# A change to a kernel

A Trainium2 kernel in Tile. Each change is traced through the code before it is run; then its result is given, and at the end why.

## The inputs

From the reference program:

~~~python
D_MODEL = 1024
BATCH = 1
SEQ = 1024
DEPTH = 1
N_MIXERS = 2
N_A_LAYERS = (DEPTH + N_MIXERS - 1) // N_MIXERS
N_B_LAYERS = DEPTH // N_MIXERS
A_HEADS = D_MODEL // 128
A_HEAD_DIM = 128
A_V_DIM = 128
Q_RANK = 256
KV_RANK = 256
IDX_HEADS = 8
IDX_DIM = 64
TOPK_MAX = 256
Q_BLOCK = 128
A_IN = Q_RANK + KV_RANK + IDX_DIM + IDX_HEADS
NUM_BUCKETS = 32
MAX_DISTANCE = 128
G_HEADS = 4
G_KD = D_MODEL // 2
G_VD = D_MODEL
G_DK = G_KD // G_HEADS
G_DV = G_VD // G_HEADS
G_RANK = 16
GATE_TAU = 16.0
CHUNK = 64
B_IN = 2 * G_KD + 2 * G_VD + G_RANK
D_FF = 2816
CONV_WIDTH = 3
EPS = 1e-6
kernel_name = "hybrid_dsa_gla_convffn"
_drawn_inputs = setup_inputs
def setup_inputs(seed: int = 0) -> dict:
    key = jax.random.key(seed)
    ks = iter(jax.random.split(key, 40))
    f32 = jnp.float32
    def w(shape, fan_in):
        return jax.random.normal(next(ks), shape, f32) * fan_in ** -0.5
    def gain(shape):
        return 1.0 + 0.05 * jax.random.normal(next(ks), shape, f32)
    def small(shape, s=0.02):
        return s * jax.random.normal(next(ks), shape, f32)
    nA, nB = N_A_LAYERS, N_B_LAYERS
    return {
        "x": jax.random.normal(next(ks), (BATCH, SEQ, D_MODEL), f32),
        "c": jax.random.normal(next(ks), (BATCH, D_MODEL), f32),
        "rel_bias": small((NUM_BUCKETS, A_HEADS), 0.2),
        "a_w_in": w((nA, D_MODEL, A_IN), D_MODEL),
        "a_g_cq": gain((nA, Q_RANK)),
        "a_g_ckv": gain((nA, KV_RANK)),
        "a_w_uq": w((nA, Q_RANK, A_HEADS * A_HEAD_DIM), Q_RANK),
        "a_w_uk": w((nA, A_HEADS, A_HEAD_DIM, KV_RANK), A_HEAD_DIM),
        "a_w_uv": w((nA, A_HEADS, KV_RANK, A_V_DIM), KV_RANK),
        "a_w_qi": w((nA, Q_RANK, IDX_HEADS * IDX_DIM), Q_RANK),
        "a_w_o": w((nA, A_HEADS * A_V_DIM, D_MODEL), A_HEADS * A_V_DIM),
        "b_w_in": w((nB, D_MODEL, B_IN), D_MODEL),
        "b_w_g2": w((nB, G_RANK, G_KD), G_RANK),
        "b_b_g": small((nB, G_KD)),
        "b_g_norm": gain((nB, G_VD)),
        "b_w_o": w((nB, G_VD, D_MODEL), G_VD),
        "ada_w": w((DEPTH, D_MODEL, 6 * D_MODEL), D_MODEL),
        "ada_b": small((DEPTH, 6 * D_MODEL)),
        "g_mix": gain((DEPTH, D_MODEL)),
        "g_ffn": gain((DEPTH, D_MODEL)),
        "f_w_in": w((DEPTH, D_MODEL, 2 * D_FF), D_MODEL),
        "f_conv_w": w((DEPTH, CONV_WIDTH, D_FF), CONV_WIDTH),
        "f_conv_b": small((DEPTH, D_FF)),
        "f_w_out": w((DEPTH, D_FF, D_MODEL), D_FF),
        "g_final": gain((D_MODEL,)),
    }
def setup_inputs(seed=0):
    import zlib
    import numpy as np
    out = dict(_drawn_inputs(seed))
    spreads = {}
    factors = {'rel_bias': 4.442, 'a_g_cq': 4.461, 'a_g_ckv': 3.092, 'g_mix': 3.35, 'f_conv_b': 6.658}
    for name, (base, spread) in spreads.items():
        noise = np.random.default_rng([zlib.crc32(name.encode()), seed]).standard_normal(out[name].shape)
        drawn = base * np.exp(spread * noise) if base else spread * noise
        out[name] = __import__('jax').numpy.asarray(drawn.astype(out[name].dtype))
    for name, factor in factors.items():
        out[name] = (out[name] * factor).astype(out[name].dtype)
    return out
~~~

## The kernel

This version passes the check below. Parts that the changes do not touch are left out, as marked.

~~~python
import heapq
import math
from contextlib import ExitStack
import numpy as np
import concourse.bass as bass
import concourse.tile as tile
from concourse import mybir
F = mybir.dt.float32
R = mybir.dt.float32r
U = mybir.dt.uint32
BF = mybir.dt.bfloat16
AF = mybir.ActivationFunctionType
OP = mybir.AluOpType
T, D, P = 1024, 1024, 128
NT, KD = T // P, D // P
H, HD, RANK = 8, 128, 256
IH, ID = 8, 64
A_IN = 584
NSEL = 256
DFF = 2816
NF = DFF // P
EPS = 1e-6
MASKED = -1.0e30
NEAR = 2 * P
NSLOT = 35
PASSES = 5
FILL_A = 4
FILL_1 = (3, 8, 13, 18, 23, 28)
FILL_2 = (0, 2, 4, 6, 8, 10)
SPLIT = 6
STEPS_D = (0, 2, 4, 6, 8, 10, 12, 14, 16, 18)
STEEP = 2.0 ** 26
TOPK_STEPS = 26
ADA_AT, ADA_STEP = 10, 0.9
ON_ACT = (5, 7)
WO_AT = (24, 32, 38, 41, 44, 46, 48, 49)
I32 = mybir.dt.int32
LATER = (1.5, 3.0, 1.5)
LEAD = 2
D_LAG = 3
APART = 5
END_DVE = {(1, 0), (1, 1), (3, 0), (3, 1), (5, 0), (5, 1), (7, 1)}
END_LATER = (0.6, 1.9, 0.9, 1.4)
LOAD_AT = (3, 3)
FO_AT = (2, 4, 7)
def body(ctx, tc, a):
    nc = tc.nc
    pe, act, dve, pool = nc.tensor, nc.scalar, nc.vector, nc.gpsimd
    const = ctx.enter_context(tc.tile_pool(name="const", bufs=1))
    big_pool = ctx.enter_context(tc.tile_pool(name="big", bufs=2))
    slots = ctx.enter_context(tc.tile_pool(name="slots", bufs=NSLOT))
    dram = ctx.enter_context(tc.tile_pool(name="dram", bufs=1, space=bass.MemoryType.DRAM))
    ctx.enter_context(tc.manual_schedule())
    psum_ctx = ctx.enter_context(ExitStack())
    psum = psum_ctx.enter_context(tc.tile_pool(name="psum", bufs=4, space=bass.MemoryType.PSUM))
    def big(shape, dt, name):
        return big_pool.tile(shape, dt, name=name, tag="big")
    def slot(shape, dt, name):
        return slots.tile(shape, dt, name=name, tag="slot")
    def bank2(name):
        return psum.tile([P, 1024], F, name=name, tag="ps")
    def col(n, name, dt=F):
        return const.tile([P, n], dt, name=name)
    def cyc(n, name, bufs, dt=F):
        return const.tile([P, n], dt, name=name, tag=name, bufs=bufs)
    def split(dst_h, dst_l, src, low):
        act.copy(dst_h, src)
        low.tensor_tensor(dst_l, src, dst_h.bitcast(F), op=OP.subtract)
    def three(out, lh, ll, rh, rl, first, last):
        pe.matmul(out, lh, rh, start=first, stop=False)
        pe.matmul(out, lh, rl, start=False, stop=False)
        pe.matmul(out, ll, rh, start=False, stop=last)
    def pipelined(units, order):
        depth = max(lag for _, lag in order)
        for r in range(len(units) + depth):
            for s, lag in order:
                if 0 <= r - lag < len(units):
                    units[r - lag][s]()
    small = const.tile([P, 8 + 48 + 16 + 4 + 22 * 4 + 6 + 8], F, name="small")
    nc.sync.dma_start(small, a["small"])
    c_t = small[:, 0:8]
    adab = small[:, 8:56]
    gmix = small[:, 56:64]
    gffn = small[:, 64:72]
    gcq = small[:, 72:74]
    gckv = small[:, 74:76]
    convw = small[:, 76:142]
    convb = small[:, 142:164]
    zval = small[:, 164:170]
    iota8 = small[:, 170:178]
    ident = const.tile([P, P], F, name="ident")
    nc.sync.dma_start(ident, a["ident"])
    misc, misc_end = slot([P, 1024], F, "misc"), [0]
    def mis(n, dt=F):
        o = misc_end[0]
        misc_end[0] = o + n
        v = misc[:, o:o + n]
        return v if dt == F else v.bitcast(dt)
    tri = mis(P)
    ones = const.tile([P, P], F, name="ones")
# ... lines 101 to 105 left out
    def ada_load(m, k):
        w = slot([P, 1024], F, f"ada{m}_{k}")
        nc.sync.dma_start(w, a["ada_w"][k * P:(k + 1) * P, m * D:(m + 1) * D])
        return w
    def ada_step(acc, w, k):
        if k == 0:
            dve.tensor_scalar(acc, w, cond[:, 0:1], None, op0=OP.mult)
        else:
            dve.scalar_tensor_tensor(acc, w, cond[:, k:k + 1], acc, op0=OP.mult, op1=OP.add)
    def ada_cols(acc, m, name):
        ps = bank2("adac")
        for k in range(KD):
            pe.matmul(ps[:, k:k + 1], acc[:, k * P:(k + 1) * P], ones[:, 0:1], start=True, stop=True)
        out = col(8, name)
        dve.tensor_tensor(out, ps[:, 0:8], adab[:, m * 8:(m + 1) * 8], op=OP.add)
        return out
    def ada_row(acc, m, name):
        row = slot([P, 1024], F, name)
        nc.sync.dma_start(row, bass.AP(tensor=a["ada_b"].tensor, offset=a["ada_b"].offset + m * D,
                                       ap=[[0, P], [1, D]]))
        ps = bank2("adar")
        for j in range(2):
            pe.matmul(ps[:, j * 512:(j + 1) * 512], ones, acc[:, j * 512:(j + 1) * 512], start=True, stop=True)
        dve.tensor_tensor(row, ps, row, op=OP.add)
        return row
    def ada_all(m):
        acc = slot([P, 1024], F, f"acc{m}")
        for k in range(KD):
            ada_step(acc, ada_load(m, k), k)
        return acc
    ada = {}
    def ada_piece(m, k):
        if k == 0:
            ada[m] = slot([P, 1024], F, f"acc{m}")
        ada_step(ada[m], ada_load(m, k), k)
    def rstd(ss, n, width, name):
        t = cyc(width, name, 4)
        dve.tensor_scalar(t, ss, 1.0 / n, EPS, op0=OP.mult, op1=OP.add)
        r = cyc(width, name + "r", 4)
        pool.tensor_tensor(r, t, mhalf.to_broadcast([P, width]), op=OP.pow)
        return r
    def bc(cols):
        return cols[:, :, None].to_broadcast([P, cols.shape[-1], P])
    def norm(src):
        ss = cyc(1, "ss", 4)
        xn = slot([P, 1024], F, "xn")
        act.activation(xn, src, AF.Square, accum_out=ss)
        rs = rstd(ss, D, 1, "rx")
        dve.tensor_scalar(xn, src, rs, None, op0=OP.mult)
        return xn
    def modulate_t(xn, amul, shift, out_h, out_l, low):
        ps = bank2("xt")
        for k in range(KD):
            pe.transpose(ps[:, k * P:(k + 1) * P], xn[:, k * P:(k + 1) * P], ident)
        t = slot([P, KD, P], F, "ht")
        dve.tensor_tensor(t, ps.rearrange("p (k t) -> p k t", k=KD), bc(amul), op=OP.mult)
        dve.tensor_tensor(t, t, bc(shift), op=OP.add)
        split(out_h, out_l, t, low)
    x_in, xns, hts = {}, {}, {}
    def load_x(t):
        x_in[t] = slot([P, 1024], F, f"x{t}")
        nc.sync.dma_start(x_in[t], a["x"][t * P:(t + 1) * P, :])
    def to_ht(t):
        ps = bank2("xt")
        for k in range(KD):
            pe.transpose(ps[:, k * P:(k + 1) * P], xns[t][:, k * P:(k + 1) * P], ident)
        hts[t] = slot([P, KD, P], R, "h_h"), slot([P, KD, P], R, "h_l")
        split(*hts[t], ps.rearrange("p (k t) -> p k t", k=KD), dve)
# ... lines 174 to 194 left out
    for k in range(KD):
        act.activation(win_h[:, k], win[k], AF.Copy, scale=a_m[:, k:k + 1])
        dve.scalar_tensor_tensor(win_l[:, k], win[k], a_m[:, k:k + 1], win_h[:, k].bitcast(F),
                                 op0=OP.mult, op1=OP.subtract)
    acc_sh = slot([P, 1024], F, "acc0")
    sh_row = slot([P, A_IN], F, "shrow")
    def shift_row():
        sh_m = ada_cols(acc_sh, 0, "sh_m")
        part = slot([P, A_IN], F, "part")
        for k in range(KD):
            if k == 0:
                dve.tensor_scalar(part, win[k], sh_m[:, 0:1], None, op0=OP.mult)
            else:
                dve.scalar_tensor_tensor(part, win[k], sh_m[:, k:k + 1], part, op0=OP.mult, op1=OP.add)
        return part
    def shift_row2(part):
        ps = bank2("shr")
        pe.matmul(ps[:, 0:256], ones, part[:, 0:256], start=True, stop=True)
        pe.matmul(ps[:, 512:840], ones, part[:, 256:584], start=True, stop=True)
        act.copy(sh_row[:, 0:256], ps[:, 0:256])
        act.copy(sh_row[:, 256:584], ps[:, 512:840])
    cq_h, cq_l, ck_h, ck_l = {}, {}, {}, {}
    ki_h = slot([P, 1024], R, "kih")
# ... lines 218 to 222 left out
    def a_mm(t):
        h_h, h_l = hts[t]
        ps_a[t] = ps = bank2("win")
        for o0, c0, n in ((0, 0, 256), (512, 256, 328)):
            for k in range(KD):
                three(ps[:, o0:o0 + n], h_h[:, k], h_l[:, k], win_h[:, k, c0:c0 + n], win_l[:, k, c0:c0 + n],
                      k == 0, k == KD - 1)
    raws = {}
    def a_raw(t):
        ps = ps_a[t]
        raws[t] = raw = slot([P, A_IN], F, "raw")
        if t < 4:
            act.copy(raw[:, 0:256], ps[:, 0:256])
            act.copy(raw[:, 256:584], ps[:, 512:840])
        else:
            dve.tensor_tensor(raw[:, 0:256], ps[:, 0:256], sh_row[:, 0:256], op=OP.add)
            dve.tensor_tensor(raw[:, 256:584], ps[:, 512:840], sh_row[:, 256:584], op=OP.add)
    def a_norm(t):
        raw = raws[t]
        ss = cyc(2, "ss2", 4)
        cn_a[t] = cn = slot([P, 640], F, "cn")
        if t < 4:
            dve.tensor_tensor(raw, raw, sh_row, op=OP.add)
        act.activation(cn[:, 0:256], raw[:, 0:256], AF.Square, accum_out=ss[:, 0:1])
        act.activation(cn[:, 256:512], raw[:, 256:512], AF.Square, accum_out=ss[:, 1:2])
        rs = rstd(ss, RANK, 2, "rc")
        act.copy(cn[:, 512:640].rearrange("p (r j) -> p r j", r=2),
                 raw[:, None, 512:576].to_broadcast([P, 2, ID]))
        dve.tensor_scalar(cn[:, 0:256], raw[:, 0:256], rs[:, 0:1], None, op0=OP.mult)
        dve.tensor_scalar(cn[:, 256:512], raw[:, 256:512], rs[:, 1:2], None, op0=OP.mult)
        wi = cyc(IH, "wi", 2)
        dve.tensor_scalar(wi, raw[:, 576:584], c_w, None, op0=OP.mult)
        dve.scalar_tensor_tensor(w_abs[:, t], wi, -1.0, wi, op0=OP.mult, op1=OP.max)
        dve.tensor_scalar(w_sgn[:, t], wi, 0.0, 2.0, op0=OP.is_ge, op1=OP.mult)
        dve.tensor_scalar(w_sgn[:, t], w_sgn[:, t], -1.0, None, op0=OP.add)
    def a_ct(t):
# ... lines 259 to 264 left out
        for j in range(5):
            pe.transpose(pt[:, j * P:(j + 1) * P], cn[:, j * P:(j + 1) * P], ident)
        cs = slot([P, 4, P], F, "cs")
        for j, g in ((0, gcq), (2, gckv)):
# ... lines 269 to 273 left out
        ts = slice(t * P, (t + 1) * P)
        act.copy(ki_h[:, ts], pt[:, 512:640])
        dve.tensor_tensor(ki_l[:, ts], pt[:, 512:640], ki_h[:, ts].bitcast(F), op=OP.subtract)
    def load_w2(src, c0, name):
        w = slot([P, 2, 512], F, name)
        nc.sync.dma_start(w, src.rearrange("(k p) n -> p k n", p=P)[:, :, c0:c0 + 512])
        wh = slot([P, 2, 512], R, name + "h")
        wl = slot([P, 2, 512], R, name + "l")
        split(wh, wl, w, pool)
        return wh, wl
    w_now = {}
    def prep(key):
        name, g = key
        w_now[key] = load_w2(a[name], g * 512, f"{name}{g}")
    wq = []
    def early():
        wq.extend(load_w2(a["a_w_qi"], 0, "wqi"))
        prep(("w_uv", 0))
        prep(("w_uv", 1))
# ... lines 293 to 295 left out
    def a_in(t):
        if t < NT:
            xns[t] = norm(x_in[t])
# ... lines 299 to 341 left out
    a_raw(6)
    kt = big([P, H, T], F, "kt")
    vv = big([P, NT, H * HD], F, "vv")
    wq_h, wq_l = wq
    def unit_kq(name, g, h, dst, ch, cl, scale):
        wh, wl = w_now[name, g]
        ps = bank2("kp")
        for hf in range(2):
            for k in range(2):
                three(ps[:, hf * 512:(hf + 1) * 512], wh[:, k, h * P:(h + 1) * P], wl[:, k, h * P:(h + 1) * P],
                      ch[hf][:, k], cl[hf][:, k], k == 0, k == 1)
        if scale:
            act.activation(dst, ps, AF.Copy, scale=scale)
        else:
            act.copy(dst, ps)
    def unit_v(g, t):
        wh, wl = w_now["w_uv", g]
        ps = bank2("vp")
        for j in range(2):
            hf, o = divmod(t + j, 4)
            for k in range(2):
                sl = slice(o * P, (o + 1) * P)
                three(ps[:, j * 512:(j + 1) * 512], ck_h[hf][:, k, sl], ck_l[hf][:, k, sl],
                      wh[:, k], wl[:, k], k == 0, k == 1)
        act.copy(vv[:, t:t + 2, g * 512:(g + 1) * 512], ps.rearrange("p (j n) -> p j n", j=2))
    qt = {}
    fill = []
    for t0 in (0, 4):
# ... lines 370 to 372 left out
    for g in range(2):
        for h in range(4):
            fill.append((("w_ukt", g), lambda g=g, h=h: unit_kq("w_ukt", g, h, kt[:, 4 * g + h], ck_h, ck_l, None)))
    for g in range(2):
        for h in range(4):
            fill.append((("w_uq", g), lambda g=g, h=h: unit_kq("w_uq", g, h, qt[4 * g + h], cq_h, cq_l, HD ** -0.5)))
    keys = [("w_uv", 0), ("w_uv", 1), ("w_ukt", 0), ("w_ukt", 1), ("w_uq", 0), ("w_uq", 1)]
    def run_fill():
        key, f = fill.pop(0)
        f()
        i = keys.index(key)
        if all(k != key for k, _ in fill) and i + 3 < len(keys):
            prep(keys[i + 3])
    qi = [slot([P, 1024], R, f"qi{h}") for h in range(IH)]
    def q_idx(hf):
        t0 = 256 if hf == 0 else 0
        for j in range(4):
            ps = bank2("qi")
# ... lines 391 to 395 left out
            v = slice(hf * 512 + t0, hf * 512 + 512)
            act.copy(ta[0:64, v], o[0:64])
            act.copy(tb[64:128, v], o[64:128])
            dve.tensor_tensor(ta[64:128, v], o[0:64], ta[0:64, v].bitcast(F), op=OP.subtract)
            dve.tensor_tensor(tb[0:64, v], o[64:128], tb[64:128, v].bitcast(F), op=OP.subtract)
# ... lines 401 to 404 left out
    ps = bank2("rb")
    pe.matmul(ps[0:H, 0:384], relb, oneh, start=True, stop=True)
    line = slot([H, 384], F, "line")
    act.copy(line, ps[0:H, 0:384])
    skew = dram.tile([H, P, 384], F, name="skew")
    nc.sync.dma_start(skew, line[:, None, :].to_broadcast([H, P, 384]))
# ... lines 411 to 427 left out
    def b_unit(t, h):
        n = (t + 1) * P
        n2 = max(n - 512, 256) if n > 512 else 0
        sc = score[t]
        ps = bank2("ix")
        q = qi[h][:, t * P:(t + 1) * P]
        for c0, w in ((0, min(n, 512)), (512, n2)):
            if w:
                pe.matmul(ps[:, c0:c0 + w], q, ki_h[:, c0:c0 + w], start=True, stop=False)
                pe.matmul(ps[:, c0:c0 + w], q, ki_l[:, c0:c0 + w], start=False, stop=True)
        rl = slot([P, 1024], F, "rl")
        act.activation(rl[:, :n], ps[:, :n], AF.Relu, scale=w_abs[:, t, h:h + 1])
        dve.scalar_tensor_tensor(sc[:, :n], rl[:, :n], w_sgn[:, t, h:h + 1], (sc if h else order)[:, :n],
                                 op0=OP.mult, op1=OP.add)
        if h == IH - 1:
            dve.tensor_tensor(sc[:, t * P:n], sc[:, t * P:n], tri, op=OP.add)
    def b_pair(t):
        score[t] = slot([P, 1024], F, f"score{t}")
        score[t + 1] = slot([P, 1024], F, f"score{t + 1}")
        return [lambda h=h, u=u: b_unit(u, h) for h in range(IH) for u in (t, t + 1)]
    def exact(tiles, thr):
        m = len(tiles)
        b = mis(m, U)
        cand = mis(m, U)
# ... lines 452 to 456 left out
        def count(op, lim):
            for i, t in enumerate(tiles):
                n = (t + 1) * P
                s = lim if isinstance(lim, float) else lim[:, i:i + 1]
                dve.tensor_scalar(eq[:, :n], score[t][:, :n], s, 0.0, op0=op, op1=OP.add,
                                  accum_out=cnt[:, i:i + 1])
        count(OP.is_ge, 0.0)
        dve.tensor_scalar(b.bitcast(I32), cnt, float(NSEL), -1.0, op0=OP.is_ge, op1=OP.add)
# ... lines 465 to 482 left out
    def topk(tiles, passes):
        m = len(tiles)
        small_end.append(misc_end[0])
        misc_end[0] = small_end[0]
# ... lines 487 to 513 left out
        def count(out, share=False):
            if share:
                dve.tensor_scalar(nthr, thr, -1.0, None, op0=OP.mult)
                for i, t in enumerate(tiles):
                    if t in ON_ACT:
                        n = (t + 1) * P
                        jk = slot([P, 1024], F, "jk")
                        act.activation(jk[:, :n], score[t][:, :n], AF.Sign, bias=nthr[:, i:i + 1],
                                       accum_out=out[:, i:i + 1])
            for i, t in enumerate(tiles):
                n = (t + 1) * P
                if not (share and t in ON_ACT):
                    dve.tensor_scalar(junks[i % 2][:, :n], score[t][:, :n], thr[:, i:i + 1], 0.0, op0=OP.is_ge, op1=OP.add,
                                      accum_out=out[:, i:i + 1])
                    yield
            if share:
                for i, t in enumerate(tiles):
                    if t in ON_ACT:
                        n = (t + 1) * P
                        dve.tensor_scalar(out[:, i:i + 1], out[:, i:i + 1], 0.5, n / 2.0, op0=OP.mult, op1=OP.add)
        def wide(mask):
            return mask[:, None, :].to_broadcast([P, 2, m])
        for it in range(passes):
            yield from count(cnt, True)
            dve.tensor_scalar(mge, cnt, float(NSEL), None, op0=OP.is_ge)
            dve.tensor_scalar(mlt, cnt, float(NSEL), None, op0=OP.is_lt)
            dve.copy_predicated(lo, wide(mge), pt)
            dve.copy_predicated(hi, wide(mlt), pt)
            if it + 1 < passes:
                dve.tensor_tensor(t1, lo[:, 1], hi[:, 1], op=OP.subtract)
                dve.reciprocal(t1, t1)
                dve.tensor_tensor(t2, hi[:, 0], lo[:, 0], op=OP.subtract)
                dve.tensor_tensor(t1, t1, t2, op=OP.mult)
# ... lines 547 to 557 left out
        dve.tensor_copy(t2, lo[:, 0])
        dve.copy_predicated(t2, mlt, hi[:, 0])
        steep = mis(m)
        dve.tensor_scalar(steep, sg, STEEP, None, op0=OP.mult)
        dve.tensor_tensor(t2, t2, steep, op=OP.mult)
        dve.tensor_scalar(t2, t2, -1.0, None, op0=OP.mult)
        best = mis(8 * m).rearrange("p (m e) -> p m e", e=8)
        for i, t in enumerate(tiles):
            n = (t + 1) * P
            pen = slot([P, 1024], F, "pen")
            act.activation(pen[:, :n], score[t][:, :n], AF.Relu, scale=steep[:, i:i + 1], bias=t2[:, i:i + 1])
            dve.scalar_tensor_tensor(pen[:, :n], score[t][:, :n], sg[:, i:i + 1], pen[:, :n],
                                     op0=OP.mult, op1=OP.subtract)
            dve.max(best[:, i], pen[:, :n])
            yield
        j8s = [mis(8), mis(8)]
        for i in range(m):
            j8 = j8s[i % 2]
            dve.scalar_tensor_tensor(j8, iota8, rank[:, i:i + 1], best[:, i], op0=OP.is_equal, op1=OP.mult,
                                     accum_out=thr[:, i:i + 1])
        dve.tensor_tensor(thr, thr, sg, op=OP.mult)
        yield from count(cnt)
        bad = mis(m)
        dve.tensor_scalar(bad, cnt, float(NSEL), None, op0=OP.not_equal)
        bads = mis(1)
        dve.tensor_reduce(out=bads, in_=bad, axis=mybir.AxisListType.X, op=OP.add)
        tot = const.tile([1, 1], F, name="tk_tot", tag="tk_tot")
        pool.tensor_reduce(out=tot, in_=bads, axis=mybir.AxisListType.C, op=OP.add)
        toti = const.tile([1, 1], I32, name="tk_toti", tag="tk_toti")
        dve.tensor_copy(toti, tot)
        some = dve.value_load(toti[0:1, 0:1], min_val=0, max_val=P * m)
        with tc.If(some != 0):
            exact(tiles, thr)
        for i, t in enumerate(tiles):
            n = (t + 1) * P
            dve.tensor_scalar(score[t][:, :n], score[t][:, :n], thr[:, i:i + 1], MASKED, op0=OP.is_lt, op1=OP.mult)
    half = col(1, "half")
    pool.memset(half, 0.5)
    dens = mis(6)
    nc.sync.dma_start(dens, a["dens"])
    o_sb = {}
    po_t = {}
    rsum_t = {}
    mns, near = {}, []
    def load_near():
        for i in range(2):
            near.append(slot([P, 4, NEAR], F, f"near{i}"))
            nc.sync.dma_start(near[i], bass.AP(tensor=skew.tensor, offset=skew.offset + 4 * i * P * 384 + 127,
                                               ap=[[383, P], [P * 384, 4], [1, NEAR]]))
    def make_mn(t, i):
        mns[t, i] = mn = slot([P, 4, NEAR], F, "mn")
        nb = near[i]
        if t < 2:
            if t == 1:
                pool.tensor_copy(mn[:, :, :P], nb[:, :, :P])
            j0 = 0 if t == 0 else P
            pool.tensor_tensor(mn[:, :, j0:j0 + P], nb[:, :, P:], tri[:, None, :].to_broadcast([P, 4, P]), op=OP.add)
        else:
            n = (t + 1) * P
            pool.tensor_tensor(mn, nb, score[t][:, None, n - NEAR:n].to_broadcast([P, 4, NEAR]), op=OP.add)
    def small_d(t, h):
        n = (t + 1) * P
        st = {}
        def qk():
            st["ps"] = ps = bank2("sm")
            pe.matmul(ps[:, 0:n], qt[h][:, t * P:n], kt[:, h, 0:n], start=True, stop=True)
            st["lg"] = lg = slot([P, 1024], F, "lg")
            mx = cyc(2, "mx", 4)
            dve.tensor_tensor_reduce(out=lg[:, :n], in0=ps[:, :n], in1=mns[t, h // 4][:, h % 4, :n], scale=-1.0,
                                     scalar=3.0e38, op0=OP.add, op1=OP.min, accum_out=mx[:, 0:1])
            rs = cyc(2, "rsm", 4)
            act.activation(lg[:, :n], lg[:, :n], AF.Exp, bias=mx[:, 0:1], scale=-1.0, accum_out=rs[:, 0:1])
            st["rs"] = rs
            if h == 0:
                o_sb[t] = slot([P, H, HD], F, f"o{t}")
        def tr():
            for k in range(t + 1):
                pe.transpose(st["ps"][:, 512 + k * P:512 + (k + 1) * P], st["lg"][:, k * P:(k + 1) * P], ident)
            act.copy(st["lg"][:, 512:512 + n], st["ps"][:, 512:512 + n])
            dve.reciprocal(st["rs"][:, 1:2], st["rs"][:, 0:1])
        def pv():
            po = st["ps"][:, 0:HD]
            for k in range(t + 1):
                pe.matmul(po, st["lg"][:, 512 + k * P:512 + (k + 1) * P], vv[:, k, h * HD:(h + 1) * HD],
                          start=k == 0, stop=k == t)
            act.activation(o_sb[t][:, h], po, AF.Copy, scale=st["rs"][:, 1:2])
        return qk, tr, pv
    def interleave(work, gen, steps, first=0):
        done = 0
        for i, f in enumerate(work):
            f()
            while gen is not None and done < (i + 1 - first) * steps / (len(work) - first):
                done += 1
                if next(gen, 0) == 0:
                    gen = None
        return gen
    def drain(gen):
        if gen is not None:
            for _ in gen:
                pass
    smalls = [[small_d(t, h) for t in range(2)] for h in range(H)]
    def emit(h, stage):
        return [smalls[h][t][stage] for t in range(2)] if 0 <= h < H else []
    def with_fills(work, at):
        out = []
        for i, f in enumerate(work):
            out += [f] + [run_fill] * at.count(i)
        return out
    for f in with_fills(b_pair(2) + b_pair(4), FILL_1):
        f()
    search = topk(tuple(range(2, SPLIT)), PASSES)
    work = with_fills(b_pair(6), FILL_2)
    nfill = 16 - FILL_A - len(FILL_1) - len(FILL_2)
    def make_small():
        for h in range(H):
            qt[h] = slot([P, T], F, f"q{h}")
        load_near()
        for t in range(2):
            for i in range(2):
                make_mn(t, i)
    work += [run_fill] * nfill + [make_small]
    for h in range(H + 2):
        work += emit(h - 2, 2)
        work += [run_fill] * (h < H)
        work += emit(h - 1, 0)
        work += emit(h - 1, 1)
    drain(interleave(work, search, TOPK_STEPS))
    def stages_d(t, h):
        n = (t + 1) * P
        nn = min(n, NEAR)
        far = n - nn
        st = {}
        def qk():
            pl = bank2("l")
            for c0 in range(0, n, 512):
                w = min(512, n - c0)
                pe.matmul(pl[:, c0:c0 + w], qt[h][:, t * P:(t + 1) * P], kt[:, h, c0:c0 + w], start=True, stop=True)
            mn = mns[t, h // 4][:, h % 4]
            lg = slot([P, 1024], F, "lg")
            st["lg"] = lg
            mx = cyc(2, "mx", 4)
            dve.tensor_tensor_reduce(out=lg[:, far:n], in0=pl[:, far:n], in1=mn[:, :nn], scale=-1.0, scalar=3.0e38,
                                     op0=OP.add, op1=OP.min, accum_out=mx[:, 0:1])
            m = mx[:, 0:1]
            if far:
                dve.tensor_tensor_reduce(out=lg[:, :far], in0=pl[:, :far], in1=score[t][:, :far], scale=-1.0,
                                         scalar=mx[:, 0:1], op0=OP.add, op1=OP.min, accum_out=mx[:, 1:2])
                m = mx[:, 1:2]
            if h == 0:
                rsum_t[t] = cyc(H, "rsum", 4)
            act.activation(lg[:, :n], lg[:, :n], AF.Exp, bias=m, scale=-1.0, accum_out=rsum_t[t][:, h:h + 1])
        def tr():
            lg = st["lg"]
            pt = bank2("pt")
            for k in range(t + 1):
                pe.transpose(pt[:, k * P:(k + 1) * P], lg[:, k * P:(k + 1) * P], ident)
            st["p"] = slot([P, 1024], F, "ptb")
            act.copy(st["p"][:, :n], pt[:, :n])
        def pv():
            if h == 0:
                po_t[t] = bank2("o")
            po = po_t[t]
            for k in range(t + 1):
                pe.matmul(po[:, h * HD:(h + 1) * HD], st["p"][:, k * P:(k + 1) * P], vv[:, k, h * HD:(h + 1) * HD],
                          start=k == 0, stop=k == t)
        def fin():
            if h == H - 1:
                po = po_t[t]
                rinv = cyc(H, "rinv", 2)
                dve.reciprocal(rinv, rsum_t[t])
                o_sb[t] = slot([P, H, HD], F, f"o{t}")
                dve.tensor_tensor(o_sb[t], po.rearrange("p (h v) -> p h v", h=H),
                                  rinv[:, :, None].to_broadcast([P, H, HD]), op=OP.mult)
        return [qk, tr, pv, fin]
    units = [stages_d(t, h) for t in range(2, NT) for h in range(H)]
    wo = []
    def prep_wo(gt_m):
        k = len(wo)
        w = slot([P, 1024], F, f"wo{k}")
        nc.sync.dma_start(w, a["w_o"][k * P:(k + 1) * P, :])
        pool.tensor_tensor(w, w, gt_m, op=OP.mult)
        wh = slot([P, 1024], R, f"woh{k}")
        wl = slot([P, 1024], R, f"wol{k}")
        split(wh, wl, w, pool)
        wo.append((wh, wl))
    side = {}
    def at(r, f):
        side.setdefault(r, []).append(f)
    r = ADA_AT
    for m, nm in ((2, "gt_m"), (3, "sh_f"), (4, "sc_f"), (5, "gt_f")):
        for k in range(KD):
            at(int(r), lambda m=m, k=k: ada_piece(m, k))
            r += ADA_STEP
        done = ada_row if m in (2, 5) else ada_cols
        at(int(r) + 3, lambda m=m, nm=nm, done=done: ada.__setitem__(nm, done(ada[m], m, nm)))
    for r in WO_AT:
        at(r, lambda: prep_wo(ada["gt_m"]))
    for t in range(NT):
        for i in range(2):
            if t >= 2:
                at(max(0, 8 * (t - 2) + 4 * i - 6), lambda t=t, i=i: make_mn(t, i))
    search = topk(tuple(range(SPLIT, NT)), PASSES)
    for r in range(len(units) + 3):
        if search is not None and r in STEPS_D:
            for _ in range(STEPS_D.count(r)):
                next(search, 0)
        if r == max(STEPS_D) + 1:
            drain(search)
            search = None
        for f in side.get(r, []):
            f()
        for s, lag in ((0, 0), (1, 1), (2, 2), (3, 3)):
            if 0 <= r - lag < len(units):
                units[r - lag][s]()
    a_f = col(8, "a_f")
    dve.scalar_tensor_tensor(a_f, ada["sc_f"], 1.0, gffn, op0=OP.add, op1=OP.mult)
    ada["a_f"] = a_f
    sh_f = ada["sh_f"]
    x1 = {}
    x_r = {}
    hm = {}
    ost, xn1 = {}, {}
    def load_xr(t):
        x_r[t] = slot([P, 1024], F, f"xr{t}")
        nc.sync.dma_start(x_r[t], a["x"][t * P:(t + 1) * P, :])
    def w0(t):
        if t == 0:
            load_xr(0)
        if t + 1 < NT:
            load_xr(t + 1)
        pt = bank2("ot")
        for k in range(KD):
            pe.transpose(pt[:, k * P:(k + 1) * P], o_sb[t][:, k], ident)
        o_h = slot([P, KD, P], R, "o_h")
        o_l = slot([P, KD, P], R, "o_l")
        ost[t] = o_h, o_l
        split(o_h, o_l, pt.rearrange("p (k t) -> p k t", k=KD), dve)
    def w1(t):
        o_h, o_l = ost[t]
        ps = bank2("wo")
        for j in range(2):
            js = slice(j * 512, (j + 1) * 512)
            for k in range(KD):
                three(ps[:, js], o_h[:, k], o_l[:, k], wo[k][0][:, js], wo[k][1][:, js], k == 0, k == KD - 1)
        x1[t] = x_r[t]
        dve.tensor_tensor(x1[t], ps, x_r[t], op=OP.add)
        xn1[t] = norm(x1[t])
    comb = {}
    def comb_big(names):
        t = big([P, 4, 4, 512], R, "comb")
        for i, nm in enumerate(names):
            h, l = t[:, 2 * i], t[:, 2 * i + 1]
            comb[nm] = (lambda k, h=h: h[:, k]), (lambda k, l=l: l[:, k]), h, l
    def w2a(t, halves):
        hf, o = divmod(t, 4)
        hm[t] = g = slot([P, KD, P], F, f"hm{t}")
        for k in range(KD):
            pe.transpose(halves[k // 4][:, k % 4], xn1[t][:, k * P:(k + 1) * P], ident)
        for i in range(2):
            ks = slice(4 * i, 4 * i + 4)
            dve.tensor_tensor(g[:, ks], halves[i], bc(ada["a_f"][:, ks]), op=OP.mult)
        dve.tensor_tensor(g, g, bc(sh_f), op=OP.add)
    def w2b(t):
        hf, o = divmod(t, 4)
        g = hm[t]
        plain, other = ("b11", "s4") if hf == 0 else ("b22", "s3")
        sl = slice(o * P, (o + 1) * P)
        base = g[:, 4 * hf:4 * hf + 4]
        ph, plo = comb[plain][2][:, :, sl], comb[plain][3][:, :, sl]
        act.copy(ph, base)
        oh, olo = comb[other][2][:, :, sl], comb[other][3][:, :, sl]
        diff = slot([P, 4, P], F, "diff")
        dve.tensor_tensor(diff, g[:, 4 - 4 * hf:8 - 4 * hf], base, op=OP.subtract)
        act.copy(oh, diff)
        pool.tensor_tensor(plo, base, ph.bitcast(F), op=OP.subtract)
        pool.tensor_tensor(olo, diff, oh.bitcast(F), op=OP.subtract)
    raw, pair, fo = {}, {}, {}
    def load_up(c, j):
        raw[c, j] = w = slot([P, 2, 4, P], F, f"fw{c}_{j}")
        nc.sync.dma_start(w, a["f_w_in"][c, :, j].rearrange("p (h k m) -> p h k m", h=2, k=4))
    def blk(n, k):
        return n, k
    prods = [
        (blk(1, 1), None, None, "s4"),
# ... lines 842 to 849 left out
    def prep_sum(c, i):
        b0, b1, op, _ = prods[i]
        pair[c, i] = None
        if b1 is None:
            wsum[c, i] = raw[c, b0[0]][:, b0[1]]
        else:
            wsum[c, i] = ring[:, nsum[0] % 2]
            nsum[0] += 1
            pool.tensor_tensor(wsum[c, i], raw[c, b0[0]][:, b0[1]], raw[c, b1[0]][:, b1[1]], op=op)
    def prep_split(c, i):
        if (c, i) not in pair:
            prep_sum(c, i)
        pair[c, i] = w = slot([P, 2, 4, P], R, f"pr{c}_{i}")
        split(w[:, 0], w[:, 1], wsum[c, i], pool)
    def load_down(c):
        fo[c] = [slot([P, 1024], F, f"fo{c}")]
        nc.sync.dma_start(fo[c][0], a["f_w_out"][c * P:(c + 1) * P, :])
    def scale_down(c):
        pool.tensor_tensor(fo[c][0], fo[c][0], ada["gt_f"], op=OP.mult)
    def prep_down(c):
        w = fo[c][0]
        wh = slot([P, 1024], R, f"foh{c}")
        wl = slot([P, 1024], R, f"fol{c}")
        split(wh, wl, w, pool)
        fo[c] = wh, wl
    ut, vt, st, gs, bank_of = {}, {}, {}, {}, {}
    def bank(name):
        return banks.tile([P, 512], F, name=name, tag="bk")
    def product(c, i):
        bank_of[c, i] = ps = bank(f"m{i}")
        w = pair[c, i]
        rh, rl = comb[prods[i][3]][:2]
        for k in range(4):
            three(ps, w[:, 0, k], w[:, 1, k], rh(k), rl(k), k == 0, k == 3)
    lo_t, hi_t = slice(0, 512), slice(512, 1024)
    def after(c, i):
        m = bank_of.get((c, i))
        if i == 1:
            vt[c] = slot([P, T], F, "v")
            act.copy(vt[c][:, hi_t], m)
            dve.tensor_tensor(vt[c][:, lo_t], bank_of[c, 0], vt[c][:, hi_t], op=OP.add)
        elif i == 2:
            ut[c] = slot([P, T], F, "u")
            act.copy(ut[c][:, lo_t], m)
        elif i == 3:
            u, v = ut[c], vt[c]
# ... lines 896 to 901 left out
        elif i == 5:
            u = ut[c]
            dve.tensor_tensor(u[:, lo_t], m, u[:, lo_t], op=OP.add)
            cw = [convw[:, j * NF + c:j * NF + c + 1] for j in range(3)]
            st[c] = s = slot([P, T], F, "conv")
            act.activation(s, u, AF.Identity, bias=convb[:, c:c + 1], scale=cw[2])
            def taps():
                dve.scalar_tensor_tensor(s[:, 1:], u[:, :T - 1], cw[1], s[:, 1:], op0=OP.mult, op1=OP.add)
                dve.scalar_tensor_tensor(s[:, 2:], u[:, :T - 2], cw[0], s[:, 2:], op0=OP.mult, op1=OP.add)
                act.activation(s, s, AF.Gelu)
            later(LATER[0], taps)
        elif i == 6:
            v = vt[c]
            dve.tensor_tensor(v[:, hi_t], m, v[:, hi_t], op=OP.add)
            def gate():
                s = st[c]
                dve.tensor_tensor(s, s, v, op=OP.mult)
                g_h = slot([P, T], R, "g_h")
                act.copy(g_h, s)
                def low():
                    g_l = slot([P, T], R, "g_l")
                    dve.tensor_tensor(g_l, s, g_h.bitcast(F), op=OP.subtract)
                    gs[c] = g_h, g_l
                later(LATER[2], low)
            later(LATER[1], gate)
    def down_unit(cs, t, j):
        ps = bank("dn")
        js = slice(j * 512, (j + 1) * 512)
        tt = slice(t * P, (t + 1) * P)
        for c in cs:
            three(ps, gs[c][0][:, tt], gs[c][1][:, tt], fo[c][0][:, js], fo[c][1][:, js], c == cs[0], c == cs[-1])
        dve.tensor_tensor(x1[t][:, js], ps, x1[t][:, js], op=OP.add)
    clock, events, serial = [0.0], [], [0]
    def later(dt, f):
        serial[0] += 1
        heapq.heappush(events, (clock[0] + dt, serial[0], f))
    def on_pe(dur, f):
        while events and events[0][0] <= clock[0]:
            heapq.heappop(events)[2]()
        f()
        clock[0] += dur
    fin = {}
    def square(t, j):
        if j == 0:
            fin[t] = slot([P, 1024], F, "y"), slot([P, 1024], F, "sq"), cyc(2, "ss2", 4), cyc(2, "rc", 4), cyc(2, "rcr", 4)
        y, sq, ss, m, _ = fin[t]
        js = slice(j * 512, (j + 1) * 512)
        act.activation(sq[:, js], x1[t][:, js], AF.Square, scale=D ** -0.5, accum_out=ss[:, j:j + 1])
        if (t, j) not in END_DVE:
            pool.tensor_tensor(y[:, js], x1[t][:, js], gfin[:, js], op=OP.mult)
    def finish(t):
        y, _, ss, m, rs = fin[t]
        pool.tensor_scalar(m[:, 0:1], ss[:, 0:1], ss[:, 1:2], EPS, op0=OP.add, op1=OP.add)
        pool.tensor_tensor(rs[:, 0:1], m[:, 0:1], mhalf, op=OP.pow)
        def scale():
            whole = t < NT - 1
            for js in [slice(0, D)] if whole else [slice(0, 512), slice(512, D)]:
                if (t, js.stop // 512 - 1) in END_DVE:
                    dve.scalar_tensor_tensor(y[:, js], x1[t][:, js], rs[:, 0:1], gfin[:, js], op0=OP.mult, op1=OP.mult)
                else:
                    act.activation(y[:, js], y[:, js], AF.Copy, scale=rs[:, 0:1])
                (nc.sync if whole or js.start else nc.scalar).dma_start(a["out"][t * P:(t + 1) * P, js], y[:, js])
        later(END_LATER[2 + t % 2], scale)
    comb_big(("b11", "s4"))
    comb_big(("b22", "s3"))
# ... lines 967 to 983 left out
    banks = ctx.enter_context(tc.tile_pool(name="banks", bufs=8, space=bass.MemoryType.PSUM))
    def two_banks():
        return [bank("xt").rearrange("p (k t) -> p k t", k=4) for _ in range(2)]
    sums = {}
    terms = {"s1": (0, 4), "s7": (4, 4), "s6": (0, 0)}
    def sum_tile(nm, o):
        if o == 0:
            sums[nm] = [slot([P, 2, 512], F, f"{nm}s{i}") for i in range(2)]
        sl = slice(o * P, (o + 1) * P)
        x, y = terms[nm]
        for i in range(2):
            dve.tensor_tensor(sums[nm][i][:, :, sl], hm[o][:, x + 2 * i:x + 2 * i + 2],
                              hm[4 + o][:, y + 2 * i:y + 2 * i + 2], op=OP.add)
    def sum_split(nm):
        h, lo = [], []
        for i in range(2):
            h.append(slot([P, 2, 512], R, f"{nm}h{i}"))
            lo.append(slot([P, 2, 512], R, f"{nm}l{i}"))
            act.copy(h[i], sums[nm][i])
            dve.tensor_tensor(lo[i], sums[nm][i], h[i].bitcast(F), op=OP.subtract)
        comb[nm] = (lambda k: h[k // 2][:, k % 2]), (lambda k: lo[k // 2][:, k % 2])
# ... lines 1005 to 1053 left out
    def run_plan(now):
        while plan and plan[0][0] <= now:
            _, _, f, arg = plan.pop(0)
            f(*arg)
    def steps(p):
        c, i = seq[p]
        q = p + LEAD
        for n in range(p, min(q + 2, len(seq))):
            if seq[n] not in summed:
                summed.add(seq[n])
                prep_sum(*seq[n])
        for n in range(p, min(q + 1, len(seq))):
            if seq[n] not in prepared:
                prepared.add(seq[n])
                prep_split(*seq[n])
        run_plan(7 * c + i)
    nd = 0
    apart = (NF - 2) * 2 * NT + 2 * APART
    for p, (c, i) in enumerate(seq):
# ... lines 1073 to 1076 left out
        if c == NF - 1:
            want = min(want, (NF - 2) * 2 * NT)
        while nd < want and downs[nd][0] in gs:
            on_pe(0.64, lambda: down_unit(downs[nd][:1], *downs[nd][1:]))
# ... lines 1081 to 1090 left out
    for t in range(NT):
        cs = [NF - 1] if t < APART else [NF - 2, NF - 1]
        for j in range(2):
            on_pe(0.64 * len(cs), lambda: down_unit(cs, t, j))
            later(END_LATER[0], lambda t=t, j=j: square(t, j))
        later(END_LATER[1], lambda t=t: finish(t))
# ... lines 1097 to 1099 left out
def _constants():
    dist = 255 - np.arange(384)
    n = np.maximum(dist, 0)
    ratio = np.log(np.maximum(n, 1).astype(np.float32) / np.float32(16)) / np.float32(math.log(8.0))
    large = np.minimum(16 + (ratio * 16).astype(np.int32), 31)
    bucket = np.where(n < 16, n, large)
    hot = (np.arange(32)[:, None] == bucket[None, :]).astype(np.float32)
    hot[31] -= 1.0
    tri = np.where(np.arange(P)[None, :] > np.arange(P)[:, None], MASKED, 0.0).astype(np.float32)
    return {"ident": np.eye(P, dtype=np.float32), "tri": tri, "onehot": hot, "dens": _quantiles()[1],
            "order": (-1.2e-38 * (1 + np.arange(T))).astype(np.float32)}
def _quantiles():
    n = (np.arange(2, NT)[None, :] * P + np.arange(P)[:, None] + 1).astype(np.float64)
    lo, hi = np.full(n.shape, -6.0), np.full(n.shape, 6.0)
    erf = np.vectorize(math.erf)
    for _ in range(50):
        mid = (lo + hi) / 2
        above = 0.5 * (1 - erf(mid / math.sqrt(2.0))) * n > NSEL
        lo, hi = np.where(above, mid, lo), np.where(above, hi, mid)
    d = n * np.exp(-lo * lo / 2) / math.sqrt(2 * math.pi)
    return lo.astype(np.float32), d.astype(np.float32)
def _arrays(i):
    c = np.ascontiguousarray
    def cols(v, n):
        return v.reshape(n, P).T
    small = np.concatenate([
        cols(i["c"][0], 8), cols(i["ada_b"][0], 48), cols(i["g_mix"][0], 8), cols(i["g_ffn"][0], 8),
        cols(i["a_g_cq"][0], 2), cols(i["a_g_ckv"][0], 2),
        cols(i["f_conv_w"][0].reshape(-1), 3 * NF), cols(i["f_conv_b"][0], NF), _quantiles()[0],
        np.tile(np.arange(8, dtype=np.float32), (P, 1))], axis=1)
    arrays = {
        "x": i["x"][0], "small": small, "ada_w": i["ada_w"][0], "ada_b": i["ada_b"][0],
        "rel_bias": i["rel_bias"], "a_w_in": i["a_w_in"][0], "a_w_qi": i["a_w_qi"][0],
        "w_uq": i["a_w_uq"][0],
        "w_ukt": i["a_w_uk"][0].transpose(2, 0, 1).reshape(RANK, H * HD),
        "w_uv": i["a_w_uv"][0].transpose(1, 0, 2).reshape(RANK, H * HD),
        "w_o": i["a_w_o"][0],
        "f_w_in": i["f_w_in"][0].reshape(KD, P, 2, NF, P).transpose(3, 1, 2, 0, 4).reshape(NF, P, 2, KD * P),
        "f_w_out": i["f_w_out"][0], "g_final": i["g_final"],
    }
    arrays.update(_constants())
    return {k: c(v) for k, v in arrays.items()}
def kernel(**inputs):
    import concourse.bacc as bacc
    from concourse.bass_utils import run_bass_kernel_spmd
    arrays = _arrays({k: np.asarray(v) for k, v in inputs.items()})
    nc = bacc.Bacc("TRN2", target_bir_lowering=False, num_devices=1)
    aps = {k: nc.dram_tensor(f"in_{k}", v.shape, mybir.dt.from_np(v.dtype), kind="ExternalInput").ap()
           for k, v in arrays.items()}
    aps["out"] = nc.dram_tensor("out_0", (T, D), F, kind="ExternalOutput").ap()
    with tile.TileContext(nc) as tc, ExitStack() as ctx:
        body(ctx, tc, aps)
    r = run_bass_kernel_spmd(nc, [{f"in_{k}": v for k, v in arrays.items()}], core_ids=[0])
    return r.results[0]["out_0"].reshape(1, T, D)
~~~

## The check

Each version is built for the chip and then run in the instruction-level simulator with its race detector on. The run must end, and the outputs must be finite and agree with the reference within bounds. A version can fail by a data race, a semaphore race, a deadlock, NaN or inf, wrong values, a read of memory that it has not written, or a refusal by the build. The simulator fills memory that was never written with NaN and refuses most reads of bytes that still belong to an earlier tile. Tile gives a tile its slot at its first write; tiles of one tag take their slots in the order in which the code first writes them, while other ready work may be reordered; a deadlock over slots is found when the kernel is built. The race detector takes semaphore waits and drains, with what follows from them, as order. Queue order serves between TensorE's matmuls and transposes, except in the row-tile case below; on another engine it does not order a compute instruction's write after an earlier compute instruction's read, whatever the distance. It also counts as data races, when nothing orders them, two engines on one PSUM bank and 32-partition quadrant, reads included; two matmuls from different row tiles of one tiling mode into one bank and quadrant; and two Pool instructions in which different Q7 cores both read or both write the same 16 partitions, the cores being counted from each operand's start partition. A wait on an engine's compute instruction covers its earlier compute instructions. Most reads of SBUF or PSUM bytes last written under another tensor's name are refused, padding included.

## Change 1, to the kernel above

~~~diff
--- before.py
+++ after.py
@@ -28,6 +28,7 @@
 FILL_1 = (3, 8, 13, 18, 23, 28)
 FILL_2 = (0, 2, 4, 6, 8, 10)
 SPLIT = 6
+LAGS = ((0, 0), (1, 2), (2, 3), (3, 4))
 STEPS_D = (0, 2, 4, 6, 8, 10, 12, 14, 16, 18)
 STEEP = 2.0 ** 26
 TOPK_STEPS = 26
@@ -676,11 +677,11 @@
             for i in range(2):
                 make_mn(t, i)
     work += [run_fill] * nfill + [make_small]
-    for h in range(H + 2):
-        work += emit(h - 2, 2)
+    for h in range(H + 3):
         work += [run_fill] * (h < H)
         work += emit(h - 1, 0)
-        work += emit(h - 1, 1)
+        work += emit(h - 2, 1)
+        work += emit(h - 3, 2)
     drain(interleave(work, search, TOPK_STEPS))
     def stages_d(t, h):
         n = (t + 1) * P
@@ -757,7 +758,7 @@
             if t >= 2:
                 at(max(0, 8 * (t - 2) + 4 * i - 6), lambda t=t, i=i: make_mn(t, i))
     search = topk(tuple(range(SPLIT, NT)), PASSES)
-    for r in range(len(units) + 3):
+    for r in range(len(units) + LAGS[-1][1]):
         if search is not None and r in STEPS_D:
             for _ in range(STEPS_D.count(r)):
                 next(search, 0)
@@ -766,7 +767,7 @@
             search = None
         for f in side.get(r, []):
             f()
-        for s, lag in ((0, 0), (1, 1), (2, 2), (3, 3)):
+        for s, lag in LAGS:
             if 0 <= r - lag < len(units):
                 units[r - lag][s]()
     a_f = col(8, "a_f")
~~~

### Trace

1. Hunks in order.
   - Hunk 1 adds `LAGS`, with `tr`, `pv` and `fin` at 2, 3 and 4.
   - Hunk 2 re-orders the small-tile loop. A round becomes fill, `qk(h-1)`, `tr(h-2)`, `pv(h-3)`, over `range(H + 3)`. It touches PSUM tag "ps", constants "rsm" and "mx", and "slot" tiles `lg` and `o`.
   - Hunk 3 extends the main loop to `len(units) + 4`.
   - Hunk 4 reads `LAGS` in that loop. It touches "ps" tiles "l", "pt" and "o", and slots `lg` and `ptb`.

2. Trip counts. The old small loop had last round h=9, with `emit(7, 2)`. The new last round is h=10, with `emit(7, 2)` from h-3, so every stage of heads 0 to 7 still runs once, and in the order qk, tr, pv. The main loop has 48 units; its last round is r=51 and runs `fin` of unit 47. No work is dropped.

3. Main loop, PSUM. Does a longer lag hold more "ps" tiles? `pl` is written and last read inside `qk`, since the logits go to `lg`. `pt` is written and copied out inside `tr`. Only `po` spans rounds. At a tile change, unit 8's `pv` (r=11) opens a new `po` before unit 7's `fin` (also r=11) releases the old one. The old lags gave the same overlap at r=10. Two `po` and two passing tiles fit four slots. Each blocked first write waits only on earlier lines, so the main loop closes for PSUM.

4. Main loop, other tags. `rsum` has 4 buffers, one per t; unit 8's first `qk` is at r=8 and unit 7's `fin` at r=11, so two are live. `mx` dies inside `qk`. `lg` lives one round longer, one more of 35 slots. The occupancy total cannot be formed, because parts of `topk` are left out, so nothing is concluded there.

5. Small loop, the PSUM lifetime. `st["ps"] = ps = bank2("sm")` is first written in `qk`. `tr` writes its upper half and reads it. `pv` writes `po = st["ps"][:, 0:HD]` and the `act.activation(o_sb[t][:, h], po, ...)` is the last reader. So an "sm" tile lives from `qk` to `pv`, and each head opens two, for t=0 and t=1. The pool is `bufs=4`, each tile 1024 fp32 = 4 KiB = two banks, so four slots fill all 8 banks that the Trainium skill's PSUM page gives.

6. Slots by hand, new order. `nfill` = 16-4-6-6 = 0, so fills run in rounds 0 to 7.
   - h=0: one fill, released by its own copy.
   - h=1: fill; then sm(0,0), sm(0,1). Live: 2.
   - h=2: fill takes a third slot and releases it; `qk(1)` opens sm(1,0), sm(1,1). Live: 4. `tr(0)` allocates no PSUM tile.
   - h=3: `run_fill` calls `bank2("kp")` and its first matmul needs a fifth slot. The four live tiles belong to heads 0 and 1. Head 0's last use is `emit(0, 2)`, at the end of this same round, after the fill, `qk(2)` and `tr(1)`.

7. Does the old order avoid this? Its round 3 began with `emit(1, 2)`; `pv(0)` had run at the start of round 2. Before the fill of round 3 no "sm" tile remained live, and after `qk(2)` only two did. The old order therefore stayed within four slots.

8. Could `pv(0)` move ahead of the fill? `pv(0)` and the fill's matmuls are both TensorE instructions, and the body is under `tc.manual_schedule()`, which appears to keep the written order. In that order the fill waits for a release by `pv(0)`'s activation, and `pv(0)` is queued behind the fill on the same engine. That is a cycle. Only a scheduler that hoists ready later work past the blocked first write would escape it, and nothing printed shows one under manual schedule.

9. A second count. `rs = cyc(2, "rsm", 4)` is written in `qk` by `accum_out` and read by the `pv` activation as scale. Heads 0 and 1 occupy all 4 buffers by the end of h=2. At h=3 `qk(2)` needs a fifth, while the release by `pv(0)` comes later in ACT's order too. This cycle is independent of the PSUM one.

10. Weighing. The main-loop lags hold nothing beyond their limits in PSUM. The small loop holds two heads' four tiles when the next "ps" tile is first written, and the release lies behind the blocked instruction on its own engine. No data is misrouted before that. The forecast is a slot deadlock found at build, first at the fill of round h=3; the residual doubt is a reordering scheduler.

Verdict before the run: it deadlocks (chance of passing: 6 in 100).

### Result

The version deadlocked.

~~~text
DeadlockException: Deadlock detected!
Tile kp_1984 (needed by I-1985, InstMatmult from kernel.py::71) is waiting for a slot of tag 'ps' of pool 'psum' (bufs=4); all of that tag's slots are held by sm_1917, sm_1925, sm_1962, sm_1969.
If the tiles on a line above must be live at the same time, raise bufs= for their tag or give some of them another tag.
  line 1151, in kernel: with tile.TileContext(nc) as tc, ExitStack() as ctx:
~~~

## Trying a fix

Steps 6 and 9 found this fault. `kp_1984` is the matmul output of round h=3's `run_fill`; `sm_1917`, `sm_1925`, `sm_1962` and `sm_1969` are the tiles of heads 0 and 1. Head 0's `pv` must precede that fill, which also frees `rsm` before `qk(2)`.

~~~diff
--- before.py
+++ after.py
@@ -679,8 +679,8 @@
     work += [run_fill] * nfill + [make_small]
     for h in range(H + 3):
+        work += emit(h - 3, 2)
         work += [run_fill] * (h < H)
         work += emit(h - 1, 0)
         work += emit(h - 2, 1)
-        work += emit(h - 3, 2)
     drain(interleave(work, search, TOPK_STEPS))
     def stages_d(t, h):
~~~

Each round now starts with `pv(h-3)`, whose `tr` ran a round earlier. That leaves two "sm" tiles; the fill passes through a third slot and `qk(h-1)` ends at four. `rsm` also peaks at four. The lags of the change remain. The risk is tag "slot": two more `lg` tiles here and one more in the main loop. A count over printed tiles, with likely sizes for hidden `topk` ones, stays near 33 of 35. Chance of passing: 86 in 100.

The patched version passed the check.

The run confirms that this order builds and passes the check; it was not run on a chip. The patch cures the fault for the check. Of the two steps that the try names, step 6 counts the tag in the message; step 9 counts `rsm`, another tag. "The lags of the change remain" holds in rounds only: each `pv` pair now follows its own `tr` pair directly, so the work of other heads that the change put between them, the fill and the `qk` pair included, no longer stands there. The distance that the change put between `qk` and `tr` is kept. The figure near 33 of 35 rests on guesses at left-out `topk` lines; the pass shows only that the tag does not deadlock.

## Why change 1 failed

The deciding rule is in the code and in Tile's slot handling: the live tiles of a tag may not exceed `bufs` when the next first write comes before any release and the release lies behind the blocked instruction on its own engine. Before the change the small loop was protected because each round began with `pv(h-2)`, so no "sm" tile was live when the fill first wrote its own. That the holders are heads 0 and 1 is inferred from the round order.

On a chip. The build stops while the instructions are being ordered, so no program exists and nothing reaches a chip.

The trace in hindsight. The forecast of the trace was right; steps 6 and 8 decided it. Step 8 rested on a guess that `tc.manual_schedule()` keeps the written order ("appears to keep"); the result fits that, since `pv(0)` did not pass the fill. Step 4 left the slot total open; the patched version keeps `LAGS`, so the main loop's longer lags do fit there. Step 9's second cycle is not shown by the message, as the build stopped earlier, and it was not run alone. The patched version does not have it: head 0's `rsm` buffers are released before `qk(2)` needs two.

To carry over. When a software pipeline's lag is lengthened, recount for every tag the tiles live from first write to last use, read or write, times tiles per stage, at the point where the next tile, of any user of that tag, is first written. Compare that with `bufs`, including unrelated work such as the fills that share the tag.
